# A change to a kernel

A Trainium2 kernel in Tile for eight cores. Each change is traced through the code before it is run; then its result is given, and at the end why.

## The inputs

From the reference program:

~~~python
D_MODEL = 1024
BATCH = 1
SEQ = 256
DEPTH = 2
HEAD_DIM = 64
N_HEADS_A = 4
N_HEADS_B = 6
N_HEADS_C = 6
WIDTH_A = N_HEADS_A * HEAD_DIM
WIDTH_B = N_HEADS_B * HEAD_DIM
WIDTH_C = N_HEADS_C * HEAD_DIM
MIX_WIDTH = WIDTH_A + WIDTH_B + WIDTH_C
DIFF_DIM = HEAD_DIM // 2
ROPE_THETA = 500000.0
ROPE_FRACTION = 4
Q_BLOCK = 128
DILATED_CONFIGS = ((128, 1), (512, 4), (2048, 16))
SW_BLOCK = 64
GRID_W = 64
NA_ROWS_MAX = 8
NA_COLS = 16
D_FF_DENSE = 2816
N_EXPERTS = 8
TOP_K = 2
D_FF_EXPERT = 3584
N_DENSE = (DEPTH + 1) // 2
N_MOE = DEPTH // 2
DEEPNORM_ALPHA = (2 * DEPTH) ** 0.25
DEEPNORM_BETA = (8 * DEPTH) ** -0.25
LN_EPS = 1e-5
NEG = -1e30
kernel_name = 'hybrid_diff_dilated_natten_moe_encoder'
_drawn_inputs = setup_float32
def setup_float32(seed: int = 0) -> dict:
    key = jax.random.key(0)
    ks = jax.random.split(key, 18)
    D = D_MODEL
    f32 = jnp.float32
    def nrm(k, shape, scale):
        return jax.random.normal(k, shape, f32) * scale
    col_scale = np.ones(3 * MIX_WIDTH, np.float32)
    off = 0
    for w in (WIDTH_A, WIDTH_B, WIDTH_C):
        col_scale[off + 2 * w: off + 3 * w] = DEEPNORM_BETA
        off += 3 * w
    return {
        'x': nrm(ks[0], (BATCH, SEQ, D), 1.0),
        'w_in': nrm(ks[1], (DEPTH, D, 3 * MIX_WIDTH), D ** -0.5) * jnp.asarray(col_scale),
        'w_out': nrm(ks[2], (DEPTH, MIX_WIDTH, D), MIX_WIDTH ** -0.5 * DEEPNORM_BETA),
        'beta_mix': 1.0 + nrm(ks[3], (DEPTH, MIX_WIDTH), 0.02),
        'diff_lambda': nrm(ks[4], (DEPTH, 4, DIFF_DIM), 0.1),
        'diff_norm_g': 1.0 + nrm(ks[5], (DEPTH, HEAD_DIM), 0.02),
        'na_rpb': nrm(ks[6], (DEPTH, N_HEADS_C, 2 * NA_ROWS_MAX - 1, 2 * NA_COLS - 1), 0.02),
        'ln1_g': 1.0 + nrm(ks[7], (DEPTH, D), 0.02),
        'ln1_b': nrm(ks[8], (DEPTH, D), 0.02),
        'ln2_g': 1.0 + nrm(ks[9], (DEPTH, D), 0.02),
        'ln2_b': nrm(ks[10], (DEPTH, D), 0.02),
        'ffn_w_gate': nrm(ks[11], (N_DENSE, D, D_FF_DENSE), D ** -0.5),
        'ffn_w_up': nrm(ks[12], (N_DENSE, D, D_FF_DENSE), D ** -0.5),
        'ffn_w_down': nrm(ks[13], (N_DENSE, D_FF_DENSE, D), D_FF_DENSE ** -0.5 * DEEPNORM_BETA),
        'moe_w_router': nrm(ks[14], (N_MOE, D, N_EXPERTS), D ** -0.5),
        'moe_w_gate': nrm(ks[15], (N_MOE, N_EXPERTS, D, D_FF_EXPERT), D ** -0.5),
        'moe_w_up': nrm(ks[16], (N_MOE, N_EXPERTS, D, D_FF_EXPERT), D ** -0.5),
        'moe_w_down': nrm(ks[17], (N_MOE, N_EXPERTS, D_FF_EXPERT, D), D_FF_EXPERT ** -0.5 * DEEPNORM_BETA),
    }
def setup_float32(seed=0):
    import zlib
    import numpy as np
    out = dict(_drawn_inputs(seed))
    spreads = {}
    factors = {'beta_mix': 7.239, 'diff_lambda': 3.895, 'diff_norm_g': 8.0, 'na_rpb': 64.0}
    for name, (base, spread) in spreads.items():
        noise = np.random.default_rng([zlib.crc32(name.encode()), seed]).standard_normal(out[name].shape)
        drawn = base * np.exp(spread * noise) if base else spread * noise
        out[name] = __import__('jax').numpy.asarray(drawn.astype(out[name].dtype))
    for name, factor in factors.items():
        out[name] = (out[name] * factor).astype(out[name].dtype)
    return out
def setup_inputs():
    return {k: jnp.asarray(v).astype(jnp.bfloat16) for k, v in setup_float32(0).items()}
~~~

## The kernel

This version passes the check below. Parts that the changes do not touch are left out, as marked.

~~~python
import math
import numpy as np
import ml_dtypes
import concourse.bass as bass
from concourse import mybir
BF = mybir.dt.bfloat16
F32 = mybir.dt.float32
I32 = mybir.dt.int32
ALU = mybir.AluOpType
AF = mybir.ActivationFunctionType
AX = mybir.AxisListType
ALL = [list(range(8))]
NEG = -1e30
ALPHA = 4 ** 0.25
EPS = 1e-5
GUW = 10304
NMIN = 48
S8 = ("core_a", "core_b", "hbm")
def input_shard_spec():
    return {
        "w_out": (None, S8, None),
        "beta_mix": (None, S8),
        "ffn_w_gate": (None, None, S8),
        "ffn_w_up": (None, None, S8),
        "ffn_w_down": (None, S8, None),
        "moe_w_gate": (None, None, None, S8),
        "moe_w_up": (None, None, None, S8),
        "moe_w_down": (None, None, S8, None),
    }
def _bf(a):
    return np.ascontiguousarray(np.asarray(a, np.float32).astype(ml_dtypes.bfloat16))
def _kind(core):
    return "A" if core < 2 else ("B" if core < 5 else "C")
def _log_table():
    logs = np.log(np.array([1.0, 2.0, 3.0]))
    best = None
    for c in np.linspace(-2, 2, 8001):
        v = (logs + c).astype(np.float32)
        q = v.astype(ml_dtypes.bfloat16).astype(np.float32)
        d = q - v
        err = d.max() - d.min()
        if best is None or err < best[0]:
            best = (err, q)
    return best[1]
def _tables():
    rope = np.zeros((8, 128, 2, 256), np.float32)
# ... lines 47 to 51 left out
    for core in range(8):
# ... lines 53 to 55 left out
        if rot:
# ... lines 57 to 59 left out
            cos, sin = np.cos(ang), np.sin(ang)
            for base in range(0, 128, per):
                for i in range(half):
                    a, b = base + i, base + half + i
                    rope[core, a, 0] = rope[core, b, 0] = cos[:, i]
                    rope[core, a, 1] = -sin[:, i]
# ... lines 66 to 68 left out
        p = np.arange(128)
        isa = 1.0 if kd == "A" else 0.0
        flags[core, :, 0] = isa
        flags[core, :, 1] = EPS if kd == "A" else 1.0
        flags[core, :, 8] = isa / 64.0
        flags[core, :, 12] = EPS * 256
        flags[core, :, 7] = -0.5
        flags[core, :, 2] = 1.0 if kd == "C" else 0.0
        sc = 32 ** -0.5 if kd == "A" else 0.125
        for h in range(2):
            inh = (p // 64) == h
            if kd == "A":
                flags[core, :, 3 + 2 * h] = sc * (inh & ((p % 64) < 32))
                flags[core, :, 4 + 2 * h] = sc * (inh & ((p % 64) >= 32))
            else:
                flags[core, :, 3 + 2 * h] = sc * inh
        t = np.arange(256)
# ... lines 86 to 89 left out
        elif kd == "C":
            cq, ck = (t % 64)[:, None], (t % 64)[None, :]
            st = np.clip(cq - 8, 0, 48)
            full = np.where((ck >= st) & (ck < st + 16), 0.0, NEG)
        else:
            full = np.zeros((256, 256))
        for c in range(2):
            bias[core, :, c] = full[c * 128:(c + 1) * 128][::-1]
    def bits(a):
        return np.ascontiguousarray(a.reshape(8, 128, -1).astype(np.float32)).view(np.uint16)
    tab = np.concatenate([_bf(perm).view(np.uint16), _bf(bias).reshape(8, 128, 512).view(np.uint16), bits(flags), bits(rope)], 2)
    return np.ascontiguousarray(tab).view(np.float32)
def kernel(tc, ins, outs):
    nc = tc.nc
    out = outs[0]
    V, A, G, T = nc.vector, nc.scalar, nc.gpsimd, nc.tensor
# ... lines 106 to 123 left out
    with contextlib.ExitStack() as es:
# ... lines 125 to 132 left out
        sp = early.enter_context(tc.sbuf_pool(name="work", bufs=1))
        def after(dma, marker):
            if marker is not None:
                tc.add_manual_dep(dma.ins, marker.ins.name, mybir.DependencyInfo(
                    mybir.DependencyClass.Sync, mybir.DependencyReason.DATA), reason="prefetch")
        def bcast(outt, int_, **kw):
            with tc.collective(replica_groups=ALL, shared_outs=[outt], sems=1) as cc:
                (recv,) = cc.sems
                inc = cc.remote_dma_broadcast_einops(outt, int_, remote_sem=recv, **kw)
                cc.wait_inc(recv, inc, acquire=[outt])
        SPD = nc.sync.dma_start
# ... lines 144 to 149 left out
        E = [mg.tile([128, GUW], BF, name=f"E{i}", tag="mg") for i in range(2)]
# ... lines 151 to 155 left out
        def load_win(l, j):
            return SPD(wins[l][:, j], ins["w_in"][l].rearrange("(k p) f -> p k f", p=128)[:, :, bass.ds(qoff + j * st, 128)])
        x = ins["x"]
        pidV = nc.vector.partition_id()
        AD = nc.scalar.dma_start
        tiny = cp.tile([128, 1], F32, name="tiny")
        V.memset(tiny[:], 0.0)
        def table(fn, marker=None):
            t_ = sm.tile([128, 1], F32, name="tt")
            a_ = A.activation(t_[:], tiny[:], fn)
            after(a_, marker)
            return a_
        tb0 = table(AF.Exp)
        cb = cp.tile([128, 320], BF, name="cb")
        ident, jrev = cb[:, 0:128], cb[:, 128:256]
        selt = cb[:, 256:320].rearrange("p (c m) -> p c m", c=2)
        xtok = sp.tile([128, 2, 1024], BF, name="xtok", tag="rcv")
        SPD(xtok[:, 0, :], x[0, 0:128, :])
        SPD(cb[:], d_cb[:, :])
        SPD(xtok[:, 1, :], x[0, 128:256, :])
        load_win(0, 1)
        tabf = sp.tile([128, 848], F32, name="tab")
        SPD(tabf[:], d_tab[bass.ds(pid, 1), :, :].rearrange("o p f -> (o p) f"))
        load_win(0, 0)
        tab = tabf[:].bitcast(BF)
# ... lines 181 to 183 left out
        rope = tabf[:, 336:848].rearrange("p (a f) -> p a f", a=2)
        rt = ins["na_rpb"]
        rpb = [sp.tile([128, 2, 2, 256], BF, name=f"rg{l}") for l in range(2)]
        pidA = nc.scalar.partition_id()
        cheadA = (pidA - 5) * ((pidA + 3) // 8) * 2
        def load_rpb(l, hs, dma=SPD, ch=chead, cs=(0, 1), bs=(0, 1)):
            for h in hs:
                for c in cs:
                    for b in bs:
                        src = bass.AP(rt[0].tensor, (ch + h) * 465 + l * 6 * 465 + (6 - 2 * c + b) * 31 - 48, [[1, 64], [31, 4], [1, 64]])
                        d_ = dma(rpb[l][64 * b:64 * b + 64, h, c, :].rearrange("p (r k) -> p r k", r=4), src)
                        if dma is AD:
                            after(d_, tb0)
            return d_
        load_rpb(0, (0,), AD, cheadA)
        load_win(0, 2)
        load_rpb(0, (1,))
        dl = cp.tile([128, 2, 128], BF, name="dl")
        AD(dl[:], ins["diff_lambda"].rearrange("l a d -> l (a d)").partition_broadcast(128))
        bet = cp.tile([128, 2], BF, name="bet")
        AD(bet[:], ins["beta_mix"].rearrange("l p -> p l"))
        gn = cp.tile([128, 2], BF, name="gn")
        for h in range(2):
            AD(gn[64 * h:64 * h + 64, :], ins["diff_norm_g"].rearrange("l p -> p l"))
        SPD(wo[0], ins["w_out"][0])
        SPD(wgF, ins["ffn_w_gate"][0].rearrange("(k p) f -> p k f", p=128))
        xres_b = sp.tile([128, 256], BF, name="xres_b")
        for q in range(4):
            SPD(xres_b[32 * q:32 * q + 32, :], x[0, bass.ds(pid * 32, 32), 256 * q:256 * q + 256])
        SPD(wuF, ins["ffn_w_up"][0].rearrange("(k p) f -> p k f", p=128))
        selqt = cp.tile([4, 128], BF, name="selqt")
        SPD(selqt[:], d_selq[:, :])
        lnp = sp.tile([4, 4, 2, 256], BF, name="lnp", tag="xa")
        for i, nm in enumerate(("ln1_g", "ln1_b", "ln2_g", "ln2_b")):
            SPD(lnp[:, i], ins[nm].rearrange("l (q f) -> q l f", q=4))
        cf = cp.tile([128, 776], F32, name="cf")
        SPD(cf[:], d_cf[:, :])
        identf, onesb, iota, onesf = cf[:, 0:128], cf[:, 128:256], cf[:, 256:768], cf[:, 768:776]
        SPD(wdF[:, 0:2, :], ins["ffn_w_down"][0, 0:256, :].rearrange("(k p) f -> p k f", p=128))
        SPD(wdF[0:96, 2, :], ins["ffn_w_down"][0, 256:352, :])
        pending = []
        def q_(cost, fn):
            pending.append((cost, fn))
        def issue(budget, marker):
            while pending and pending[0][0] <= budget:
                cost, fn = pending.pop(0)
                budget -= cost
                after(fn(), marker)
        def issue_upto(n, marker):
            while pending and not (len(wgus) == n and pending[0][0] == 1.39 and len(pending) % 6 == 0):
                cost, fn = pending.pop(0)
                after(fn(), marker)
        wr = cp.tile([128, 8, 8], BF, name="wr")
        mb = cp.tile([128, 512], BF, name="mb")
        g2b = cp.tile([128, 2, 128], BF, name="g2b")
        upper, ones_b = mb[:, 0:128], mb[:, 128:256]
        aI = mb[:, 256:512].rearrange("p (i m) -> p i m", i=2)
        wdp = mw.tile([128, 4, 1024], BF, name="wdp")
        wgus = []
        def ld_gu(e, nm, o, h):
            if o == 0 and h == 0:
                w = mg.tile([128, GUW], BF, name="wgu", tag="mg")
                G.memset(w[:, 7168:7232], 0.0)
                wgus.append(w)
            ks = slice(4 * h, 4 * h + 4)
            return SPD(wgus[e][:, 0:7168].rearrange("p (k f) -> p k f", k=8)[:, ks, o:o + 448], ins[nm][0, e].rearrange("(k p) f -> p k f", p=128)[:, ks])
        def ld_dn(e, a, n):
            return SPD(wgus[e][:, 7232:10304].rearrange("p (k f) -> p k f", k=3)[:, a:a + n], ins["moe_w_down"][0, e, a * 128:(a + n) * 128, :].rearrange("(k p) f -> p k f", p=128))
        for j in (1, 0, 2):
            q_(1.46, lambda j=j: load_win(1, j))
        q_(0.8, lambda: SPD(wo[1], ins["w_out"][1]))
        for h in range(2):
            for c in range(2):
                for b in range(2):
                    q_(0.4, lambda h=h, c=c, b=b: load_rpb(1, (h,), cs=(c,), bs=(b,)))
        for e in range(8):
            for nm, o in (("moe_w_gate", 0), ("moe_w_up", 448)):
                for h in range(2):
                    q_(1.39, lambda e=e, nm=nm, o=o, h=h: ld_gu(e, nm, o, h))
            q_(1.6, lambda e=e: ld_dn(e, 0, 2))
            q_(0.8, lambda e=e: ld_dn(e, 2, 1))
            if e == 2:
                for t in range(2):
                    q_(1.6, lambda t=t: SPD(wdp[64 * t:64 * t + 64], ins["moe_w_down"][0].rearrange("(j two) r d -> two r j d", two=2)[t, 384:448]))
                q_(0.45, lambda: SPD(wr[:], ins["moe_w_router"][0].rearrange("(k p) e -> p k e", p=128)))
                q_(0.36, lambda: SPD(mb[:], d_mb[:, :]))
                for i_, nm in enumerate(("ln2_g", "ln2_b")):
                    q_(0.2, lambda i_=i_, nm=nm: SPD(g2b[:, i_, :], ins[nm][1:2, bass.ds(pid * 128, 128)].rearrange("o d -> (o d)").partition_broadcast(128)))
        zero = cp.tile([128, 128], BF, name="zero")
        zmov = cp.tile([128, 512], BF, name="zmov")
        V.memset(zero[:], 0.0)
        V.memset(zmov[:], 0.0)
        marks = {}
        def warm(n, marker):
            pool_, tg_ = (pm, "m") if marks.get("pb_closed") else (pb, "big")
            wt_ = pool_.tile([128, 512], F32, name="warm", tag=tg_)
            for _ in range(n):
                after(T.matmul(wt_[:], zero[:], zmov[:], start=True, stop=True), marker)
        issue(4.4, None)
        warm(6, None)
        xT = sp.tile([128, 8, 256], BF, name="xT", tag="xc")
        for half in range(2):
            tp = pm.tile([128, 4, 256], BF, name="tp0", tag="m")
# ... lines 287 to 291 left out
        def make_lam(l):
            li = 0.8 - 0.6 * math.exp(-0.3 * l)
            pr = sm.tile([128, 2, 32], F32, name="pr")
            d4 = dl[:, l, :].rearrange("p (a b d) -> p a b d", a=2, b=2)
            V.tensor_tensor(pr[:], d4[:, :, 0, :], d4[:, :, 1, :], op=ALU.mult)
            ss = sm.tile([128, 2], F32, name="ss")
            V.tensor_reduce(ss[:], pr[:], axis=AX.X, op=ALU.add)
            ee = sm.tile([128, 2], F32, name="ee")
            A.activation(ee[:], ss[:], AF.Exp)
            df = sm.tile([128, 1], F32, name="df")
            V.scalar_tensor_tensor(df[:], ee[:, 1:2], -li, ee[:, 0:1], op0=ALU.add, op1=ALU.subtract)
            nl = cp.tile([128, 1], F32, name=f"nlam{l}")
            V.tensor_tensor(nl[:], df[:], flg[:, 0:1], op=ALU.mult)
            nlam.append(nl)
            t0 = sm.tile([128, 1], F32, name="t0")
            V.tensor_scalar(t0[:], gn[:, l:l + 1], 1.0 - li, -1.0, op0=ALU.mult, op1=ALU.add)
            V.tensor_scalar(t0[:], t0[:], flg[:, 0:1], 1.0, op0=ALU.mult, op1=ALU.add)
            fv = cp.tile([128, 1], F32, name=f"fv{l}")
            V.tensor_tensor(fv[:], t0[:], bet[:, l:l + 1], op=ALU.mult)
            fvec.append(fv)
        lnb = sp.tile([128, 4, 2, 256], BF, name="lnb")
        def make_lnb(mk):
            for i in range(4):
                ps = pm.tile([128, 512], F32, name="ps", tag="m")
                after(T.matmul(ps[:], selqt[:], lnp[:, i].rearrange("p a f -> p (a f)"), start=True, stop=True), mk)
                A.copy(lnb[:, i].rearrange("p a f -> p (a f)"), ps[:])
        mhalf = cp.tile([128, 1], F32, name="mhalf")
# ... lines 319 to 321 left out
        jrevC = sp.tile([128, 128], BF, name="jrevC")
        V.tensor_scalar(jrevC[:], jrev, flg[:, 2:3], None, op0=ALU.mult)
        def attention(l, mov, stat):
# ... lines 325 to 328 left out
            for i in (1, 0):
                ps = pm.tile([128, 256], F32, name="qk%d" % i, tag="m")
                for k in range(8):
                    mk = T.matmul(ps[:], w[:, i, k, :], mov(k), start=(k == 0), stop=(k == 7))
                    if i == 1 and k == 0:
                        first = mk
                qk.append(ps)
            v_ps = pm.tile([128, 2, 128], F32, name="v_ps", tag="m")
            for j, i in enumerate((1, 0)):
                bf = sp.tile([128, 256], BF, name="qkb%d" % i, tag="qkb%d" % i)
                A.copy(bf[:], qk[j][:])
                t1 = sp.tile([128, 256], F32, name="t1", tag="t1%d" % i)
                V.tensor_tensor(t1[:], qk[j][:], rope[:, 0, :], op=ALU.mult)
                rp = pm.tile([128, 256], F32, name="rp", tag="m")
                T.matmul(rp[:], perm, bf[:], start=True, stop=True)
                t2 = sp.tile([128, 256], F32, name="t2", tag="t2%d" % i)
                V.tensor_tensor(t2[:], rp[:], rope[:, 1, :], op=ALU.mult)
                r = sp.tile([128, 256], BF, name="qkr%d" % i, tag="qkr%d" % i)
                V.tensor_tensor(r[:], t1[:], t2[:], op=ALU.add)
                qkr.append(r)
            kr, qr = qkr
            for c in range(2):
                for k in range(8):
                    T.matmul(v_ps[:, c, :], stat(k, c), w[:, 2, k, :], start=(k == 0), stop=(k == 7))
            v_sb = sp.tile([128, 2, 128], BF, name="v_sb", tag="v_sb")
            qm = sp.tile([128, 2, 2, 256], BF, name="qm", tag="qm")
# ... lines 355 to 359 left out
            p_sb = [sp.tile([128, 2, 2, 256], BF, name="p_sb%d" % h, tag="p_sb%d" % h) for h in range(2)]
            sums = [sm.tile([128, 2, 2], F32, name="sums%d" % h) for h in range(2)]
            rs = sm.tile([128, 2, 2], F32, name="rs")
            coef = sm.tile([128, 2, 2], F32, name="coef")
            nmx = [[sm.tile([128, 2], F32, name="nmx%d%d" % (h, m)) for m in range(2)] for h in range(2)]
            s0c = [sm.tile([128, 2], F32, name="s0c%d" % h) for h in range(2)]
            pc = sp.tile([128, 2, 2, 256], BF, name="pc", tag="pc")
            pT = sp.tile([128, 2, 2, 256], BF, name="pT", tag="pT")
            ssq = [sm.tile([128, 2], F32, name="ssq%d" % h) for h in range(2)]
            bas = sm.tile([128, 2, 2], F32, name="bas")
            fac = [sm.tile([128, 2], F32, name="fac%d" % h) for h in range(2)]
            osq = sp.tile([128, 2, 64], F32, name="osq", tag="osq")
            on = sp.tile([128, 2, 2, 64], BF, name="on", tag="on")
            ms_ = tc.manual_schedule(engines={mybir.EngineType.DVE, mybir.EngineType.Activation})
            ms_.__enter__()
            for h in range(2):
                for m in range(2):
                    s_ps = pb.tile([128, 2, 256], F32, name="s_ps", tag="big")
# ... lines 378 to 385 left out
            def scale_o(h):
                V.tensor_tensor(on[:, :, h, :], o_l[h][:], fac[h][:].rearrange("p (c o) -> p c o", o=1).to_broadcast([128, 2, 64]), op=ALU.mult)
            pts = [None, None]
            def mix(h):
                V.reciprocal(rs[:, h], sums[h][:, 1])
                V.scalar_tensor_tensor(coef[:, h], sums[h][:, 0], nlam[l][:], rs[:, h], op0=ALU.mult, op1=ALU.mult)
                pts[h] = pm.tile([128, 2, 256], BF, name="pt_ps", tag="m")
                for c in range(2):
                    V.scalar_tensor_tensor(pc[:, h, c, :], p_sb[h][:, 1, c, :], coef[:, h, c:c + 1], p_sb[h][:, 0, c, :], op0=ALU.mult, op1=ALU.add)
                    for kc in range(2):
                        T.transpose(pts[h][:, kc, c * 128:(c + 1) * 128], pc[:, h, c, kc * 128:(kc + 1) * 128], ident)
            def weigh(h):
                V.tensor_copy(pT[:, h], pts[h][:])
                o_ps = pm.tile([128, 2, 64], F32, name="o_ps", tag="m")
                o_l.append(o_ps)
                for c in range(2):
                    for kc in range(2):
                        mko = T.matmul(o_ps[:, c, :], pT[:, h, kc, c * 128:(c + 1) * 128], v_sb[:, kc, 64 * h:64 * h + 64], start=(kc == 0), stop=(kc == 1))
                for c in range(2):
                    A.activation(osq[:, c, :], o_ps[:, c, :], AF.Square, accum_out=ssq[h][:, c:c + 1])
                return mko
            def norm(h):
                V.scalar_tensor_tensor(bas[:, h], ssq[h][:], flg[:, 8:9], s0c[h][:], op0=ALU.mult, op1=ALU.add)
                G.tensor_tensor(fac[h][:], bas[:, h], mhalf[:].to_broadcast([128, 2]), op=ALU.pow)
            def den2(h):
                V.scalar_tensor_tensor(s0c[h][:], sums[h][:, 0], flg[:, 1:2], sums[h][:, 0], op0=ALU.mult, op1=ALU.mult)
# ... lines 412 to 424 left out
            ot_ps = pm.tile([128, 256], BF, name="ot_ps", tag="m")
            for c in range(2):
                T.transpose(ot_ps[:, c * 128:(c + 1) * 128], on[:, c].rearrange("p h d -> p (h d)"), ident)
            oT = sp.tile([128, 256], BF, name="oT", tag="oT")
            V.tensor_scalar(oT[:], ot_ps[:], fvec[l][:], None, op0=ALU.mult)
            ms_.__exit__(None, None, None)
            return first, lambda c, hf, ps: T.matmul(ps, oT[:, c::2], w_out[:, hf * 512:(hf + 1) * 512], start=True, stop=True)
        def rs_ln(proj, xres, gi, nm, npre, pool=None):
            src = sp.tile([128, 2, 1024], BF, name="src", tag="src")
            for hf in range(2):
                for c in range(2):
                    ps = pm.tile([128, 512], F32, name="part", tag="m")
                    proj(c, hf, ps[:])
                    mk = (V.tensor_copy if c == 0 else A.copy)(src[:, c, hf * 512:(hf + 1) * 512], ps[:])
            issue(npre, mk)
            warm(6 if nm != "a" else 2, mk)
            if nm == "a":
                make_lnb(mk)
            rcv = sp.tile([128, 2, 1024], BF, name="rcv" + nm, tag="rcv")
            bcast(rcv[:], src[:], rearrange="R (S t) c f -> S (R t) c f")
            stp = pm.tile([128, 2], F32, name="stp", tag="m")
            T.matmul(stp[:], onesb, flg[:, 11:13], start=True, stop=False)
            y = pm.tile([128, 256], F32, name="y", tag="m")
            for q in range(4):
                for c in range(2):
                    mky = T.matmul(y[32 * q:32 * q + 32, :], selt[:, c, :], rcv[:, c, 256 * q:256 * q + 256], start=(c == 0), stop=(c == 1))
            marks["src"] = mk
            warm(2, mky)
            z = sp.tile([128, 256], F32, name="z", tag="z")
            st2 = sm.tile([128, 2], F32, name="st2")
            V.scalar_tensor_tensor(z[:], xres[:], ALPHA, y[:], op0=ALU.mult, op1=ALU.add, accum_out=st2[:, 0:1])
            junk = sp.tile([128, 256], F32, name="junk", tag="junk")
            A.activation(junk[:], z[:], AF.Square, accum_out=st2[:, 1:2])
            T.matmul(stp[:], onesb, st2[:], start=False, stop=True)
            var = sm.tile([128, 1], F32, name="var")
            mean = sm.tile([128, 2], F32, name="mean")
            mk = V.tensor_copy(mean[:], stp[:])
            if nm != "c":
                warm(3, mk)
            V.scalar_tensor_tensor(var[:], mean[:, 0:1], mean[:, 0:1], mean[:, 1:2], op0=ALU.mult, op1=ALU.subtract, reverse1=True)
            rstd = sm.tile([128, 1], F32, name="rstd")
            G.tensor_tensor(rstd[:], var[:], mhalf[:], op=ALU.pow)
            g_, b_ = lnb[:, 2 * (gi % 2), gi // 2, :], lnb[:, 2 * (gi % 2) + 1, gi // 2, :]
            zg = sp.tile([128, 256], F32, name="zg", tag="zg")
            V.scalar_tensor_tensor(zg[:], z[:], mean[:, 0:1], g_, op0=ALU.subtract, op1=ALU.mult)
            xb = (pool or sp).tile([128, 256], BF, name="xb", tag="xb")
            V.scalar_tensor_tensor(xb[:], zg[:], rstd[:], b_, op0=ALU.mult, op1=ALU.add)
            def residual():
                xn = (pool or sp).tile([128, 256], F32, name="xn" + nm, tag="xn" + nm)
                V.scalar_tensor_tensor(xn[:], zg[:], rstd[:], b_, op0=ALU.mult, op1=ALU.add)
                return xn
            return xb, residual
        def gather_T(xb, nm, need_stat, npre):
            tp = pm.tile([128, 2, 128], BF, name="tp", tag="m")
            for j in range(2):
                T.transpose(tp[:, j, :], xb[:, j * 128:(j + 1) * 128], ident)
            xs = sp.tile([128, 256], BF, name="xs", tag="xs")
# ... lines 482 to 484 left out
            xa = sp.tile([128, 8, 256], BF, name="xa" + nm, tag="xa")
            bcast(xa[:], xs[:], repeat="R p f -> S p R f")
            mov = lambda k: xa[:, :, k * 32:(k + 1) * 32]
            if not need_stat:
                return mov, None
            xc = sp.tile([128, 8, 256], BF, name="xc" + nm, tag="xc")
            xav = xa[:].rearrange("p r (k t) -> p k r t", k=8)
            for i in range(4):
                (A.copy if i == 3 else V.tensor_copy)(xc[:, 2 * i:2 * i + 2, :].rearrange("p k (r t) -> p k r t", r=8), xav[:, 2 * i:2 * i + 2])
            stat = lambda k, c: xc[:, k, c * 128:(c + 1) * 128]
            return mov, stat
        _, proj = attention(0, lambda k: xT[:, k, :], lambda k, c: xT[:, k, c * 128:(c + 1) * 128])
        xres0 = sp.tile([128, 256], F32, name="xres0", tag="xres0")
        G.tensor_copy(xres0[:], xres_b[:])
        xb, res = rs_ln(proj, xres0, 0, "a", 4.1)
        mov, _ = gather_T(xb, "a", False, 10.0)
        xn = res()
        hF = sp.tile([128, 3, 256], BF, name="hF")
        for fc in range(3):
            n = 128 if fc < 2 else 96
            hp = pm.tile([128, 2, 256], F32, name="hp", tag="m")
            for i, wt in enumerate((wgF, wuF)):
                for k in range(8):
                    T.matmul(hp[0:n, i, :], wt[:, k, fc * 128:fc * 128 + n], mov(k), start=(k == 0), stop=(k == 7))
            th = sp.tile([128, 256], F32, name="th", tag="th%d" % (fc % 2))
            lastsilu = A.activation(th[0:n, :], hp[0:n, 0, :], AF.Silu)
            V.tensor_tensor(hF[0:n, fc, :], th[0:n, :], hp[0:n, 1, :], op=ALU.mult)
        table(AF.Exp, lastsilu)
        def proj_ffn(c, hf, ps):
            for fc in range(3):
                n = 128 if fc < 2 else 96
                T.matmul(ps, hF[0:n, fc, c::2], wdF[0:n, fc, hf * 512:(hf + 1) * 512], start=(fc == 0), stop=(fc == 2))
        xb, res = rs_ln(proj_ffn, xn, 1, "b", 5.0)
        mov, stat = gather_T(xb, "b", True, 16.5)
        xn = res()
        _, proj = attention(1, mov, stat)
        xb, res = rs_ln(proj, xn, 2, "c", 5.2, mw)
        xn = res()
        tf_ps = pm.tile([128, 2, 128], F32, name="tf_ps", tag="m")
        for j in range(2):
            T.transpose(tf_ps[:, j, :], xn[:, j * 128:(j + 1) * 128], identf)
        xnT = mw.tile([128, 2, 128], F32, name="xnT")
        mk = A.copy(xnT[:], tf_ps[:])
        issue(1.7, mk)
        xt1 = mw.tile([128, 2, 1024], BF, name="xt1")
        wrf = cp.tile([128, 8, 8], F32, name="wrf")
        after(G.tensor_copy(wrf[:], wr[:]), marks["src"])
        with tc.collective(replica_groups=ALL, shared_outs=[xt1[:]], sems=1) as cc:
            (recv,) = cc.sems
# ... lines 534 to 541 left out
        sp = es.enter_context(tc.sbuf_pool(name="moe", bufs=1))
        lg = pm.tile([32, 8], F32, name="lg", tag="m")
# ... lines 544 to 546 left out
        lgs = sm.tile([32, 8], F32, name="lgs")
        mk = V.tensor_copy(lgs[:], lg[:])
        GU = []
        for i in range(4):
            t = pg.tile([128, 2, 256], F32, name=f"gu{i}")
            z_i = T.matmul(t[:].rearrange("p a f -> p (a f)"), zero[:], mb[:], start=True, stop=True)
            after(z_i, mk)
            GU.append(t)
        warm(3, mk)
        m8 = sm.tile([32, 8], F32, name="m8")
        V.max(m8[:], lgs[:])
        nm1 = sm.tile([32, 1], F32, name="nm1")
        V.tensor_scalar(nm1[:], m8[:, 0:1], -1.0, None, op0=ALU.mult)
        ex = sm.tile([32, 8], F32, name="ex")
        ex_i = A.activation(ex[:], lgs[:], AF.Exp, bias=nm1[:])
        table(AF.Silu, ex_i)
        msk = sm.tile([32, 8], F32, name="msk")
        den = sm.tile([32, 1], F32, name="den")
        V.scalar_tensor_tensor(msk[:], lgs[:], m8[:, 1:2], ex[:], op0=ALU.is_ge, op1=ALU.mult, accum_out=den[:])
        V.reciprocal(den[:], den[:])
        cmb = cp.tile([32, 8], F32, name="cmb")
        V.tensor_scalar(cmb[:], msk[:], den[:], None, op0=ALU.mult)
        ca = cp.tile([128, 2, 8], F32, name="ca")
        bcast(ca[:], cmb[:], repeat="R (t c) f -> S (R t) c f", sizes={"c": 2})
        M = sm.tile([128, 2, 8], BF, name="M")
        mk = V.tensor_scalar(M[:], ca[:], 0.0, None, op0=ALU.is_gt)
        issue_upto(6, mk)
        Mc = sm.tile([128, 8], F32, name="Mc")
        V.tensor_tensor(Mc[:], M[:, 0, :], M[:, 1, :], op=ALU.add)
        Eb = sm.tile([128, 16], BF, name="Eb")
        V.memset(Eb[:], 0.0)
        V.tensor_tensor_scan(Eb[:, 1:9], onesf[:, 0:8], Mc[:], 0.0, op0=ALU.mult, op1=ALU.add)
        pos = pm.tile([128, 2, 8], F32, name="pos", tag="m")
        cnt = pm.tile([128, 16], F32, name="cnt", tag="m")
# ... lines 581 to 585 left out
        cs = sm.tile([1, 16], F32, name="cs")
        V.tensor_copy(cs[:, 0:9], cnt[0:1, 0:9])
        ci = sp.tile([1, 16], I32, name="ci")
# ... lines 589 to 591 left out
        pm1 = sm.tile([128, 2, 8], F32, name="pm1")
        mkp = V.scalar_tensor_tensor(pm1[:], pos[:], 1.0, M[:], op0=ALU.add, op1=ALU.mult)
        warm(6, mkp)
        ph = sm.tile([128, 2], F32, name="ph")
        V.tensor_reduce(ph[:], pm1[:], axis=AX.X, op=ALU.max)
        pl = sm.tile([128, 2], F32, name="pl")
        V.tensor_reduce(pl[:], pm1[:], axis=AX.X, op=ALU.add)
        V.tensor_tensor(pl[:], pl[:], ph[:], op=ALU.subtract)
        P = sp.tile([128, 2, 512], BF, name="P", tag="obP")
        P2 = sp.tile([128, 2, 512], BF, name="P2")
        for sh in range(2):
            hs = slice(sh * 256, sh * 256 + 256)
            for c in range(2):
                V.tensor_scalar(P2[:, c, hs], iota[:, hs], pl[:, c:c + 1], None, op0=ALU.is_equal)
                V.scalar_tensor_tensor(P[:, c, hs], iota[:, hs], ph[:, c:c + 1], P2[:, c, hs], op0=ALU.is_equal, op1=ALU.add)
        xgp = sp.tile([128, 8, 768], BF, name="xgp", tag="xgp")
        after(G.memset(xgp[:, :, 512:768], 0.0), mkp)
        for sh in range(2):
            for kp in range(4):
                gp = pm.tile([128, 2, 256], F32, name="gp", tag="m")
                for kk in range(2):
                    k = 2 * kp + kk
                    for c in range(2):
                        T.matmul(gp[:, kk, :], xt1[:, c, k * 128:(k + 1) * 128], P[:, c, sh * 256:sh * 256 + 256], start=(c == 0), stop=(c == 1))
                xg_last = (V.tensor_copy if kp % 2 == 0 else A.copy)(xgp[:, 2 * kp:2 * kp + 2, sh * 256:sh * 256 + 256], gp[:])
        gh = sm.tile([128, 2], F32, name="gh")
        gl = sm.tile([128, 2], F32, name="gl")
        gj = sm.tile([128, 8], F32, name="gj")
        for c in range(2):
            V.scalar_tensor_tensor(gj[:], pm1[:, c, :], ph[:, c:c + 1], ca[:, c, :], op0=ALU.is_equal, op1=ALU.mult, accum_out=gh[:, c:c + 1])
        V.tensor_reduce(gl[:], ca[:], axis=AX.X, op=ALU.add)
        V.tensor_tensor(gl[:], gl[:], gh[:], op=ALU.subtract)
        ghb = sp.tile([128, 2, 2], BF, name="ghb")
        V.tensor_copy(ghb[:, :, 0], gh[:])
        V.tensor_tensor(ghb[:, :, 1], gl[:], gh[:], op=ALU.subtract)
        PGT = sp.tile([128, 4, 2, 128], BF, name="PGT")
        gs = sp.tile([128, 4], F32, name="gs")
        xt1v = xt1[:, :, bass.ds(pidV * 128, 128)]
        xr = cp.tile([128, 2, 128], F32, name="xr")
        after(V.tensor_scalar(xr[:], xt1v, ALPHA, None, op0=ALU.mult), xg_last)
        def regs(ap, eng, lo, hi):
            return nc.values_load_multi_w_load_instructions(
                ap, engines=[eng], min_val=lo, max_val=hi,
                skip_runtime_bounds_check_because="clamped to this range on the vector engine")[1]
        ET = mybir.EngineType
        nP = regs(ci[0:1, 8:16], ET.PE, 1, 256)
        oA = regs(ci[0:1, 0:8], ET.Activation, 0, 512)
        oV = regs(ci[0:1, 0:8], ET.DVE, 0, 512)
        oG = regs(ci[0:1, 0:8], ET.Pool, 0, 512)
        ypk = sp.tile([128, 8, 768], BF, name="ypk")
        h_all = [sp.tile([128, 4, 256], BF, name=f"h{i}") for i in range(2)]
        for i in range(2):
            after(G.memset(h_all[i][64 - 64 * i:128 - 64 * i, 3, :], 0.0), mkp)
        xgc = []
        def gate_up(e):
            w = wgus[e]
            if e == 0:
                xg = xgp
            else:
                xg = sp.tile([128, 8, 256], BF, name="xgs", tag="xgs%d" % (e % 3))
                if e <= 2:
                    V.tensor_copy(xg[:], xgp[:, :, bass.ds(oV[e], 256)])
                else:
                    xgc.append(G.tensor_copy(xg[:], xgp[:, :, bass.ds(oG[e], 256)]))
            r = nc.tensor.shape_register(e)
            nc.tensor.move_shape([r], [[(1, nP[e])]])
            h = h_all[e % 2]
            lo = slice(0, 64) if e % 2 == 0 else slice(64, 128)
            last = 384 if e % 2 == 0 else 320
            for pr in range(2):
                gs, us = GU[2 * pr], GU[2 * pr + 1]
                for t, base in ((gs, 0), (us, 448)):
                    for j in range(2):
                        fc = 2 * pr + j
                        s0 = base + (fc * 128 if fc < 3 else last)
                        for k in range(8):
                            T.matmul(t[:, j, :].shape_from_register(r), w[:, k * 896 + s0:k * 896 + s0 + 128], xg[:, k, 0:256].shape_from_register(r), start=(k == 0), stop=(k == 7))
                sg = sp.tile([128, 2, 256], F32, name="sg", tag="sg%d" % pr)
                if pr == 0:
                    A.activation(sg[:], gs[:, 0:2, :], AF.Silu)
                    V.tensor_tensor(h[:, 0:2, :], sg[:], us[:], op=ALU.mult)
                else:
                    A.activation(sg[:], gs[:, 0:2, :], AF.Silu)
                    V.tensor_tensor(h[:, 2, :], sg[:, 0, :], us[:, 0, :], op=ALU.mult)
                    V.tensor_tensor(h[lo, 3, :], sg[lo, 1, :], us[lo, 1, :], op=ALU.mult)
            return r
        def down(e, r):
            w = wgus[e]
            h = h_all[e % 2]
            for hf in range(2):
                for d2 in range(2):
                    yp = Y[2 * hf + d2]
                    for dd in range(2):
                        d = hf * 4 + 2 * d2 + dd
                        for fc in range(4):
                            lw = w[:, 7232 + fc * 1024 + d * 128:7232 + fc * 1024 + (d + 1) * 128] if fc < 3 else wdp[:, e // 2, d * 128:(d + 1) * 128]
                            T.matmul(yp[:, dd, :].shape_from_register(r), lw, h[:, fc, :].shape_from_register(r), start=(fc == 0), stop=(fc == 3))
                    o = oA[e] if hf == 0 else oV[e]
                    (A.copy if hf == 0 else V.tensor_copy)(ypk[:, 4 * hf + 2 * d2:4 * hf + 2 * d2 + 2, bass.ds(o, 256)], yp[:])
        Y = []
        prev = None
        for e in range(8):
            r = gate_up(e)
            if e == 0:
                pgt_ps = pm.tile([128, 4, 2, 128], BF, name="pgt_ps", tag="m")
                gs_ps = pm.tile([128, 4], F32, name="gs_ps", tag="m")
                for sc in range(4):
                    ss_ = slice(sc * 128, sc * 128 + 128)
                    for c in range(2):
                        T.transpose(pgt_ps[:, sc, c, :], P[:, c, ss_], ident)
                    for c in range(2):
                        T.matmul(gs_ps[:, sc:sc + 1], P[:, c, ss_], ghb[:, c, 0:1], start=(c == 0), stop=False)
                        T.matmul(gs_ps[:, sc:sc + 1], P2[:, c, ss_], ghb[:, c, 1:2], start=False, stop=(c == 1))
                A.copy(PGT[:], pgt_ps[:])
                A.copy(gs[:], gs_ps[:])
                for i in range(4):
                    t = pm.tile([128, 2, 256], F32, name="yacc", tag="m")
                    T.matmul(t[:].rearrange("p a f -> p (a f)"), zero[:], mb[:], start=True, stop=True)
                    Y.append(t)
            if prev is not None:
                down(*prev)
            prev = (e, r)
            if e >= 1:
                issue_upto(min(e + 6, 8), None)
        down(*prev)
        rya = [sp.tile([128, 8, 256], BF, name=f"rya{i}", tag=("xgs0", "xgs1")[i]) for i in range(2)]
        with tc.collective(replica_groups=ALL, shared_outs=[rya[0][:], rya[1][:]], sems=2) as cc:
            incs = [cc.remote_dma_broadcast_einops(rya[i][:], ypk[:, :, 256 * i:256 * i + 256], remote_sem=cc.sems[i], rearrange="R p S f -> S p R f") for i in range(2)]
            for i in range(2):
                cc.wait_inc(cc.sems[i], incs[i], acquire=[rya[i][:]])
        ys = sp.tile([128, 4, 128], BF, name="ys")
        for i in range(2):
            acc = pm.tile([128, 2, 128], F32, name="acc", tag="m")
            for j in range(2):
                for R in range(8):
                    T.matmul(acc[:, j, :], rya[i][:, R, j * 128:(j + 1) * 128], ident, start=(R == 0), stop=(R == 7))
            for j in range(2):
                V.tensor_scalar(ys[:, 2 * i + j, :], acc[:, j, :], gs[:, 2 * i + j:2 * i + j + 1], None, op0=ALU.mult)
        f_ps = [pm.tile([128, 128], F32, name="f_ps", tag="m") for _ in range(2)]
        zf = sp.tile([128, 2, 128], F32, name="zf")
        zq = sp.tile([128, 2, 128], F32, name="zq")
        stf = sp.tile([128, 2, 2], F32, name="stf")
        for c in range(2):
            for sc in range(4):
                T.matmul(f_ps[c][:], PGT[:, sc, c, :], ys[:, sc, :], start=(sc == 0), stop=(sc == 3))
            V.scalar_tensor_tensor(zf[:, c, :], xr[:, c, :], 1.0, f_ps[c][:], op0=ALU.mult, op1=ALU.add, accum_out=stf[:, 0, c:c + 1])
            A.activation(zq[:, c, :], zf[:, c, :], AF.Square, accum_out=stf[:, 1, c:c + 1])
        sta = sp.tile([128, 8, 4], F32, name="sta")
        bcast(sta[:], stf[:].rearrange("p a c -> p (a c)"), repeat="R p f -> S p R f")
        sts = sp.tile([128, 4], F32, name="sts")
        V.tensor_reduce(sts[:], sta[:].rearrange("p r f -> p f r"), axis=AX.X, op=ALU.add)
        V.tensor_scalar(sts[:], sts[:], 1.0 / 1024, None, op0=ALU.mult)
        m2 = sp.tile([128, 2], F32, name="m2")
        V.tensor_tensor(m2[:], sts[:, 0:2], sts[:, 0:2], op=ALU.mult)
        V.scalar_tensor_tensor(m2[:], sts[:, 2:4], EPS, m2[:], op0=ALU.add, op1=ALU.subtract)
        rstd = sp.tile([128, 2], F32, name="frstd")
        G.tensor_tensor(rstd[:], m2[:], mhalf[:].to_broadcast([128, 2]), op=ALU.pow)
        fs = sp.tile([128, 2, 128], BF, name="fs")
# ... lines 750 to 753 left out
        fa = sp.tile([128, 2, 8, 128], BF, name="fa", tag="xgs2")
# ... lines 755 to 759 left out
        for c in range(2):
            SPD(ot[:, c, :], fa[:, c].rearrange("p r f -> p (r f)"))
~~~

## The check

Each version is built for the chip and then run in the instruction-level simulator with its race detector on. The run must end, and the outputs must be finite and agree with the reference within bounds. A version can fail by a data race, a semaphore race, a deadlock, NaN or inf, wrong values, a read of memory that it has not written, or a refusal by the build. The simulator fills memory that was never written with NaN and refuses most reads of bytes that still belong to an earlier tile. Tile gives a tile its slot at its first write; tiles of one tag take their slots in the order in which the code first writes them, while other ready work may be reordered; a deadlock over slots is found when the kernel is built.

## Change 1, to the kernel above

~~~diff
--- before.py
+++ after.py
@@ -657,23 +657,28 @@
             nc.tensor.move_shape([r], [[(1, nP[e])]])
             h = h_all[e % 2]
             lo = slice(0, 64) if e % 2 == 0 else slice(64, 128)
-            last = 384 if e % 2 == 0 else 320
             for pr in range(2):
-                gs, us = GU[2 * pr], GU[2 * pr + 1]
-                for t, base in ((gs, 0), (us, 448)):
-                    for j in range(2):
-                        fc = 2 * pr + j
-                        s0 = base + (fc * 128 if fc < 3 else last)
-                        for k in range(8):
-                            T.matmul(t[:, j, :].shape_from_register(r), w[:, k * 896 + s0:k * 896 + s0 + 128], xg[:, k, 0:256].shape_from_register(r), start=(k == 0), stop=(k == 7))
+                gt, us = GU[2 * pr], GU[2 * pr + 1]
+                if pr == 0:
+                    parts = ((gt, 0, 0, 1), (gt, 1, 128, 1), (us, 0, 448, 1), (us, 1, 576, 1))
+                else:
+                    parts = ((gt, 0, 256, 1), (gt, 1, 384, 2), (us, 0, 704, 1))
+                for t, j, s0, na in parts:
+                    for k in range(8):
+                        if na == 1:
+                            lw = w[:, k * 896 + s0:k * 896 + s0 + 128]
+                        else:
+                            lw = w[:, k * 896:(k + 1) * 896].rearrange("p (a f) -> p a f", a=2)[:, :, s0:s0 + 64]
+                        T.matmul(t[:, j, :].shape_from_register(r), lw, xg[:, k, 0:256].shape_from_register(r), start=(k == 0), stop=(k == 7))
                 sg = sp.tile([128, 2, 256], F32, name="sg", tag="sg%d" % pr)
                 if pr == 0:
-                    A.activation(sg[:], gs[:, 0:2, :], AF.Silu)
+                    A.activation(sg[:], gt[:, 0:2, :], AF.Silu)
                     V.tensor_tensor(h[:, 0:2, :], sg[:], us[:], op=ALU.mult)
                 else:
-                    A.activation(sg[:], gs[:, 0:2, :], AF.Silu)
+                    A.activation(sg[64:128, 1, :], gt[0:64, 1, :], AF.Silu)
+                    A.activation(sg[:, 0, :], gt[:, 0, :], AF.Silu)
+                    V.tensor_tensor(h[lo, 3, :], sg[64:128, 1, :], gt[64:128, 1, :], op=ALU.mult)
                     V.tensor_tensor(h[:, 2, :], sg[:, 0, :], us[:, 0, :], op=ALU.mult)
-                    V.tensor_tensor(h[lo, 3, :], sg[lo, 1, :], us[lo, 1, :], op=ALU.mult)
             return r
         def down(e, r):
             w = wgus[e]
~~~

### Trace

1. The diff, in order.
 - `last` is removed. `gs` becomes `gt` inside `gate_up`.
 - The generic loop over `(gs,0),(us,448)` and `j` becomes the explicit list `parts`. It touches `GU[0..3]`, `w` columns and `xg`.
 - For `na == 2` the stationary operand is a three-dimensional view of `w`, [128, 2, 64].
 - The `pr == 0` activation is only renamed.
 - In `pr == 1` one full activation becomes two: `sg[64:128, 1, :]` from `gt[0:64, 1, :]`, and `sg[:, 0, :]` from `gt[:, 0, :]`.
 - The write of `h[lo, 3, :]` comes before `h[:, 2, :]`. It now takes `gt[64:128, 1, :]` from PSUM and `sg[64:128, 1, :]`.

2. Plain column offsets. `ld_gu` fills `w[:, 0:7168]` as eight k rows of 896, gate at 0:448 and up at 448:896.
 - Old `pr=0`: gate 0 and 128, up 448 and 576. New `parts` gives 0, 128, 448, 576.
 - Old `pr=1, j=0`: gate 256, up 448+256=704. New: 256 and 704.
 - For k=7 the largest plain slice ends at 7·896+704+128=7104, below 7168. These offsets agree.

3. The combined slice. `w[:, k*896:(k+1)*896].rearrange("p (a f) -> p a f", a=2)[:, :, 384:448]` picks columns 384..447 (gate tail) and 448+384..895 (up tail), 128 in all. At k=0 these are 384..447 and 832..895; at k=3, 3072..3135 and 3520..3583; at k=7, 6656..6719 and 7104..7167. Output row p<64 is then gate tail p, and row 64+p is up tail p. The DMAs write all these bytes: `o:o+448` with o=0 and 448, `ks` halves 0..3 and 4..7.

4. Is that stationary operand legal? Its partition dimension is dim 0 over 128 rows, stepping one row; the later dims, steps 448 and 1, remain within the row. The Trainium skill's SBUF page says later dims are element steps along the partition, which this view obeys. Free count is 2·64=128, matching the 128 output partitions. The kernel already passes stepped stationaries (`oT[:, c::2]`), though with one free dim. The skill's fast-weight-load column-step limits are −1023 to 1024, and 448 lies inside, but it does not say how a two-dim stationary is treated there. That leaves a small builder risk and no rule broken.

5. The zero pad. `G.memset(w[:, 7168:7232], 0.0)` fed the old up slice at base 832, whose last k ran to 7232. That reader is gone. The memset stays as the first write of the slot, a tracked access in the tile's release. No wait depends on a reader that vanished.

6. PSUM accumulation. Each `GU` tile is 2·256·4=2048 bytes, one bank. In `pr=1`, `gt` j=0 runs k=0..7, then j=1 runs k=0..7; the j=1 `start` clears the bank's bits only after the j=0 group has ended, and no j=0 matmul follows. `us` has only the j=0 group. No two groups are open in one bank. Columns past `nP[e]` retain the initial zero product of `zero` and `mb`, or an earlier expert's finite value. `GU[3]` j=1 holds the initial zeros and is not read now.

7. Values for e=0. `lo` is 0:64. `sg[64+p, 1]` = silu(gate tail p); `gt[64+p, 1]` = up tail p; the product goes to `h[p, 3]`. `h_all[0][64:128, 3]` is zeroed by the memset, and `wdp[0:64, 0]` carries rows 384..447 for expert 0. For e=3, `lo` is 64:128; `h_all[1][0:64, 3]` is zero and `wdp[64:128, 1]` is expert 3's tail. For e=7 the same half and `wdp[64:128, 3]`. The result equals the old one term by term.

8. Operand partitions. The activation reads 64 partitions from start 0 and writes from start 64. The multiply reads both inputs at start 64 and writes at 0 or 64. The Vector page models input and output start quadrants separately, so differing starts are accounted for; they only decide whether an instruction is held. Its hang clause concerns two SBUF inputs in different quadrants; here one input is SBUF and one PSUM, both at 64. The one-PSUM-input limit is kept too. The output `h` is bf16 in SBUF, so PSUM write width does not arise.

9. Are all bytes read written first? In `pr=1`, `sg[0:64, 1, :]` is now never written. Its readers are `sg[64:128, 1, :]`, written by the first activation, and `sg[:, 0, :]`, written by the second. `gt[0:64,1]` and `gt[64:128,1]` are both written by the combined group over its first nP columns and by the zero matmul beyond. `down` reads all of `h[:, 3]`: one half multiplied, the other memset.

10. Bank conflict: can ACT's read of `gt[:, 0, :]` meet the DVE's read of `gt[64:128, 1, :]`? Same bank, overlapping quadrants 2 and 3, and two reads do collide on the chip. Before, the DVE never read the gate bank. The two are accesses to one Tile tensor, and Tile's bank tracking serializes any same-bank pair of two engines within a tensor. The activation on `[:, 0, :]` comes first in the code, so the multiply waits for it as well as for `sg`. The next expert's matmuls into `GU[2]` wait likewise for the DVE reader. The suspicion closes there.

11. Slots and waits. `sg1` is written by ACT and read by DVE; the next expert's tile waits for those two multiplies. The multiplies depend on activations and matmuls earlier in the code, so no cycle forms. DVE order of `h[...,3]` before `h[:,2]` affects disjoint columns.

12. Names. `gt`, `parts`, `na`, `lw` are set before use inside `gate_up`; `last` has no remaining reader. Outer `gs`, the gate-sum tile, is still written by `A.copy(gs[:], gs_ps[:])` and read at `ys`; the rename leaves it untouched.

13. Weighing. No wrong offset, unwritten read or open group was found. The riskiest new access is the DVE read of `gt[64:128, 1, :]` beside ACT on one bank, closed by the same-tensor bank serialization; the second is the two-dim stationary, whose builder acceptance is not printed. The forecast is a pass.

Verdict before the run: it passes the check (chance of passing: 85 in 100).

### Result

The version was refused by the build.

~~~text
AssertionError: matmul: the stationary operand (lhsT) lowers to [[10304, 128], [448, 2], [1, 64]], which must be a [K, M] pattern with exactly one free dimension (got 3 dims including the partition dim); slice or rearrange lhsT so its free dims merge (the compiler back end: "RHS AP can only have one free dimension")
~~~

## Trying a fix

The build refuses the lhsT of the `na == 2` matmul. In its pattern, 10304 is the row length `GUW` of `w` over 128 partitions, `[448, 2]` steps from gate half to up half of one k row, and `[1, 64]` walks a tail. Gate tail sits at 384..447 and up tail at 832..895, so the two free dims cannot merge; a stationary may have only one. The change's `rearrange` slice set this off. Step 4 judged it legal, leaving only a builder risk. A repair that keeps the combined product must supply both tails as one evenly stepped run of 128 columns. Two 64-column matmuls would give up the combined product. Loading the up tail at 448..511 and the other up columns at 512..895 makes the run 384..511 contiguous and keeps it. The up slices then start at 512, 640 and 768.

~~~diff
--- before.py
+++ after.py
@@ -134,6 +134,7 @@
         def after(dma, marker):
             if marker is not None:
-                tc.add_manual_dep(dma.ins, marker.ins.name, mybir.DependencyInfo(
-                    mybir.DependencyClass.Sync, mybir.DependencyReason.DATA), reason="prefetch")
+                for d_ in (dma if isinstance(dma, list) else [dma]):
+                    tc.add_manual_dep(d_.ins, marker.ins.name, mybir.DependencyInfo(
+                        mybir.DependencyClass.Sync, mybir.DependencyReason.DATA), reason="prefetch")
         def bcast(outt, int_, **kw):
             with tc.collective(replica_groups=ALL, shared_outs=[outt], sems=1) as cc:
@@ -247,5 +248,9 @@
                 wgus.append(w)
             ks = slice(4 * h, 4 * h + 4)
-            return SPD(wgus[e][:, 0:7168].rearrange("p (k f) -> p k f", k=8)[:, ks, o:o + 448], ins[nm][0, e].rearrange("(k p) f -> p k f", p=128)[:, ks])
+            dst = wgus[e][:, 0:7168].rearrange("p (k f) -> p k f", k=8)
+            srcw = ins[nm][0, e].rearrange("(k p) f -> p k f", p=128)
+            if o == 0:
+                return SPD(dst[:, ks, 0:448], srcw[:, ks])
+            return [SPD(dst[:, ks, 512:896], srcw[:, ks, 0:384]), SPD(dst[:, ks, 448:512], srcw[:, ks, 384:448])]
         def ld_dn(e, a, n):
             return SPD(wgus[e][:, 7232:10304].rearrange("p (k f) -> p k f", k=3)[:, a:a + n], ins["moe_w_down"][0, e, a * 128:(a + n) * 128, :].rearrange("(k p) f -> p k f", p=128))
@@ -661,13 +666,10 @@
                 gt, us = GU[2 * pr], GU[2 * pr + 1]
                 if pr == 0:
-                    parts = ((gt, 0, 0, 1), (gt, 1, 128, 1), (us, 0, 448, 1), (us, 1, 576, 1))
+                    parts = ((gt, 0, 0), (gt, 1, 128), (us, 0, 512), (us, 1, 640))
                 else:
-                    parts = ((gt, 0, 256, 1), (gt, 1, 384, 2), (us, 0, 704, 1))
-                for t, j, s0, na in parts:
+                    parts = ((gt, 0, 256), (gt, 1, 384), (us, 0, 768))
+                for t, j, s0 in parts:
                     for k in range(8):
-                        if na == 1:
-                            lw = w[:, k * 896 + s0:k * 896 + s0 + 128]
-                        else:
-                            lw = w[:, k * 896:(k + 1) * 896].rearrange("p (a f) -> p a f", a=2)[:, :, s0:s0 + 64]
+                        lw = w[:, k * 896 + s0:k * 896 + s0 + 128]
                         T.matmul(t[:, j, :].shape_from_register(r), lw, xg[:, k, 0:256].shape_from_register(r), start=(k == 0), stop=(k == 7))
                 sg = sp.tile([128, 2, 256], F32, name="sg", tag="sg%d" % pr)
~~~

Every stationary is now a plain 128-column slice, and the three loads per k row cover 0..895, so nothing read is unwritten. Each up load becomes two DMAs inside one queued entry, so the modulo-6 count in `issue_upto` is unchanged, and `after` orders both. SBUF and PSUM totals stay the same. The remaining risk is a fault hidden behind the refusal: the activation from partitions 0..63 to 64..127, or the multiply that writes `h[lo, 3, :]` at another start. Neither breaks a stated rule, so a pass is likely. Chance of passing: 88 in 100.

The patched version passed the check.

The patched version passed the check and was not run on a chip. The patch cures the fault: the combined lhsT is a plain 128-column slice, and the combined product stays. It gives up the single DMA for each up half, so eight experts with two halves add 16 DMAs. Passing the list in `after` was not tested alone. The memset of `w[:, 7168:7232]` still fills columns that no printed matmul reads.

## Why change 1 failed

The rule comes from the message: a stationary operand is a [K, M] pattern with exactly one free dimension. Two free dimensions, each with a count above 1, merge only when the outer step equals the inner step times the inner count, whatever their total count; here the outer step is 448 and the inner product 64. Before the change each gate or up stationary was one plain slice of 128 adjacent columns in `w`, so the question never arose.

On a chip. The build refuses this version, so no program exists and nothing reaches a chip.

The trace in hindsight. Step 4 stopped at the right operand and let it through. It computed "Free count is 2·64=128" and took support from "The kernel already passes stepped stationaries (`oT[:, c::2]`), though with one free dim". A single stepped dimension is one pair; the new view has two pairs that do not merge. The partition rule and the column-step range that the step used judge other properties of the operand, yet it ended with "no rule broken".

What the printed code showed: the stationaries printed there are whole tiles, plain column slices, views with integer indices or stepped slices (`oT[:, c::2]`, `hF[0:n, fc, c::2]`), each with one free dimension, while multi-dimensional views appear on the moving side, as in `mov = lambda k: xa[:, :, k * 32:(k + 1) * 32]`. The new operand was the first of its shape among the printed stationaries.

Step 13 ranked this second and placed the PSUM bank read first, although step 4 had left its acceptance open. The patched version keeps that bank read unchanged and passed, which agrees with the closing of step 10. The column counts in steps 2 and 3 recount correctly.

To carry over. When a change gives a matmul a new stationary operand, by `rearrange`, by slicing or otherwise, write out its lowered [step, count] pairs and see whether the free dims merge into one; a correct element count does not make it legal.
